# A change to a kernel

A Trainium2 kernel in Tile. Each change is traced through the code before it is run; then its result is given, and at the end why.

## The inputs

From the reference program:

~~~python
D_MODEL = 1024
BATCH = 1
SEQ = 512
DEPTH = 1
PLE_DIM = 256
EPS = 1e-6
GLA_HEADS = 4
GLA_DK = D_MODEL // 2 // GLA_HEADS
GLA_DV = D_MODEL // GLA_HEADS
GLA_RANK = 16
GLA_TAU = 16.0
GLA_CHUNK = 64
GLA_QK_W = GLA_HEADS * GLA_DK
GLA_V_W = GLA_HEADS * GLA_DV
ATT_GROUPS = ((128, 1), (512, 4), (2048, 16))
ATT_HEADS_PER_GROUP = 4
ATT_HEAD_DIM = 128
N_ATT_GROUPS = len(ATT_GROUPS)
N_ATT_HEADS = N_ATT_GROUPS * ATT_HEADS_PER_GROUP
ATT_W = ATT_HEADS_PER_GROUP * ATT_HEAD_DIM
ATT_BLOCK = 128
REL_BUCKETS = 32
REL_MAX_DIST = 2048
D_FF = 4 * D_MODEL
NEG_INF = -1e30
SPLIT_SIZES = (GLA_QK_W, GLA_QK_W, GLA_V_W, GLA_V_W, GLA_RANK,
               N_ATT_GROUPS * 3 * ATT_W, 2 * D_MODEL)
IN_COLS = sum(SPLIT_SIZES)
kernel_name = "hybrid_gla_dilated_attn_gated_block"
_drawn_inputs = setup_inputs
def setup_inputs(seed: int = 0) -> dict:
    key = jax.random.key(seed)
    ks = jax.random.split(key, 20)
    def nrm(k, shape, scale):
        return jax.random.normal(k, shape, jnp.float32) * scale
    return {
        "x": nrm(ks[0], (BATCH, SEQ, D_MODEL), 1.0),
        "p": nrm(ks[1], (DEPTH, BATCH, SEQ, PLE_DIM), 1.0),
        "ln1": 1.0 + nrm(ks[2], (DEPTH, D_MODEL), 0.02),
        "w_in": nrm(ks[3], (DEPTH, D_MODEL, IN_COLS), D_MODEL ** -0.5),
        "w_a2": nrm(ks[4], (DEPTH, GLA_RANK, GLA_QK_W), GLA_RANK ** -0.5),
        "b_a": nrm(ks[5], (DEPTH, GLA_QK_W), 0.1),
        "gla_gn": 1.0 + nrm(ks[6], (DEPTH, GLA_V_W), 0.02),
        "w_o_gla": nrm(ks[7], (DEPTH, GLA_V_W, D_MODEL), GLA_V_W ** -0.5),
        "w_o_attn": nrm(ks[8], (DEPTH, ATT_W, D_MODEL), ATT_W ** -0.5),
        "w_out": nrm(ks[9], (DEPTH, D_MODEL, D_MODEL), D_MODEL ** -0.5),
        "ln2": 1.0 + nrm(ks[10], (DEPTH, D_MODEL), 0.02),
        "w_mlp1": nrm(ks[11], (DEPTH, D_MODEL, D_FF), D_MODEL ** -0.5),
        "w_mlp2": nrm(ks[12], (DEPTH, D_FF, D_MODEL), D_FF ** -0.5),
        "ln3": 1.0 + nrm(ks[13], (DEPTH, D_MODEL), 0.02),
        "w_pp": nrm(ks[14], (DEPTH, PLE_DIM, D_MODEL), PLE_DIM ** -0.5),
        "w_pg": nrm(ks[15], (DEPTH, D_MODEL, D_MODEL), D_MODEL ** -0.5),
        "rel_bias": nrm(ks[16], (REL_BUCKETS, N_ATT_HEADS), 0.5),
        "ln_f": 1.0 + nrm(ks[17], (D_MODEL,), 0.02),
    }
def setup_inputs(seed=0):
    import zlib
    import numpy as np
    out = dict(_drawn_inputs(seed))
    spreads = {}
    factors = {'ln1': 4.029,
     'b_a': 3.896,
     'gla_gn': 8.0,
     'ln2': 12.282,
     'ln3': 200.0,
     'ln_f': 23.689,
     'rel_bias': 2.988,
     'p': 8.0,
     'w_pp': 8.0,
     'w_pg': 8.0}
    for name, (base, spread) in spreads.items():
        noise = np.random.default_rng([zlib.crc32(name.encode()), seed]).standard_normal(out[name].shape)
        drawn = base * np.exp(spread * noise) if base else spread * noise
        out[name] = __import__('jax').numpy.asarray(drawn.astype(out[name].dtype))
    for name, factor in factors.items():
        out[name] = (out[name] * factor).astype(out[name].dtype)
    return out
~~~

## The kernel

This version passes the check below. Parts that the changes do not touch are left out, as marked.

~~~python
import math
from contextlib import ExitStack
import numpy as np
import concourse.bass as bass
import concourse.tile as tile
from concourse import mybir
from concourse._compat import with_exitstack
F32 = mybir.dt.float32
F32R = mybir.dt.float32r
I32 = mybir.dt.int32
AF = mybir.ActivationFunctionType
OP = mybir.AluOpType
AX = mybir.AxisListType
PSUM = bass.MemoryType.PSUM
DRAM = bass.MemoryType.DRAM
P = 128
T = 512
D = 1024
KC = D // P
EPS = 1e-6
NEG = -1e30
HD_SCALE = 128 ** -0.5
NS = 4
GQ, GK, GV, GR, GHA, ATT, GATE = 0, 512, 1024, 2048, 3072, 3088, 7696
def att_col(g, which):
    return ATT + (g * 3 + which) * 512
QUADS = ("quad", "quadh", "quadt", "quadw", "quadk")
TIGHTS = ("og",)
CHAINED = ("r", "gb", "ga", "og", "wo")
MLP2 = (("A11", 0), ("S1", 0), ("A11", 1), ("A11", 2), ("S2", 0), ("S1", 1), ("A11", 3), ("S4", 0), ("S2", 1), ("S1", 2),
        ("A12", 0), ("S4", 1), ("S2", 2), ("S1", 3), ("A12", 1), ("S4", 2), ("S2", 3), ("A12", 2), ("S3", 0), ("S4", 3),
        ("S3", 1), ("S3", 2), ("S3", 3), ("A12", 3), ("A22", 0), ("A22", 1), ("A22", 2), ("A22", 3))
XOF = {"A11": "B11", "S1": "T1", "S2": "T2", "S4": "B22", "A12": "B21", "S3": "T3", "A22": "T4"}
SEVEN = (0, 1, 2, 3)
STORED = tuple(("S1", c) for c in SEVEN) + (("S3", 0), ("S3", 1))
def weight_units():
    u = []
    def fm(name, src, col, n, row=0):
        for j in range(n):
            u.append((f"{name}.{j}", "fm", src, row, col + j * P))
    def quad(name, src, col, kind="quad", chunk=0):
        for m, k in ((0, 0), (1, 0), (1, 1), (0, 1)):
            u.append((f"{name}.A{m + 1}{k + 1}", kind, src, 2 * chunk + k, col + m * (256 if kind == "quadt" else P)))
    def quadk(name, src, cs):
        for m, k in ((0, 0), (1, 0), (1, 1), (0, 1)):
            for i in range(2):
                u.append((f"{name}.A{m + 1}{k + 1}.{i}", "quadk", src, (4 * k + 2 * i) * P, cs[m]))
    def quadw(name, src, cs, chunk=0):
        for m, k in ((0, 0), (1, 0), (1, 1), (0, 1)):
            for i in range(2):
                u.append((f"{name}.A{m + 1}{k + 1}.{i}", "quadw", src, 4 * chunk + 2 * i + k, cs[m]))
# ... lines 52 to 64 left out
    quadw("r", "w_in", (GR, GR + 512))
    quadw("gb", "w_in", (GATE + D, GATE + D + 512))
    quadw("ga", "w_in", (GATE, GATE + 512))
    quadk("og", "w_o_gla", (0, 512))
    u.append(("pp0.0", "tm", "w_pp", 0, 0))
    quadk("wo", "w_out", (0, 512))
    u.append(("pp1.0", "tm", "w_pp", 0, 512))
    for q in range(8):
        quad(f"m1q{q}", "w_mlp1", q * 512, "quadh")
    for c in SEVEN:
        quadw(f"m2c{c}", "w_mlp2", (0, 512), c)
    quadk("pg", "w_pg", (0, 512))
    return u
UNITS = weight_units()
UNIT = {u[0]: i for i, u in enumerate(UNITS)}
STAGES = (("A11", "B11", "a"), ("S1", "T1", "c"), ("A22", "T4", "d"), ("S2", "T2", "a"), ("A12", "B21", "b"),
          ("S4", "B22", "c"), ("S3", "T3", "a"))
BEGIN = {0: (((0, 0), "a"),), 1: (((1, 1), "c"),), 2: (((1, 0), "d"),), 3: (((0, 1), "a"),)}
END = {4: (((0, 0), "b"),), 5: (((0, 1), "c"),), 6: (((1, 1), "a"), ((1, 0), "a"))}
WIDE = (("A11", "B11", "a"), ("S1", "T1", "c"), ("S2", "T2", "a"), ("A12", "B21", "b"), ("S3", "T3", "a"),
        ("S4", "B22", "c"), ("A22", "T4", "a"))
TIGHT = tuple(WIDE[i] for i in (0, 1, 3, 2, 4, 5, 6))
BEGINS = {"A11": ((0, 0), "a"), "S1": ((1, 1), "c"), "S2": ((0, 1), "a")}
ENDS = {"A12": ((0, 0), "b"), "S3": ((1, 1), "a"), "S4": ((0, 1), "c"), "A22": ((1, 0), "a")}
LATE = tuple(WIDE[i] for i in (0, 1, 2, 5, 4, 3, 6))
SUMS = {"S1": ("A21", "A22"), "S4": ("A12",), "S3": ("A11", "A21")}
def wide_order(name):
    return LATE if name == "pg" else TIGHT if name in TIGHTS else WIDE
def operand_order():
    names = []
    for name, kind, *_ in UNITS:
        if name == f"m2c{SEVEN[0]}.A11.0":
            names += [f"m2c{c}.{a}.{i}" for a, c in MLP2 for i in range(2)]
        elif name.startswith("m2c"):
            continue
        elif kind not in QUADS:
            names.append(name)
        elif name.endswith("A11"):
            names += [f"{name[:-3]}{a}" for a, _, _ in STAGES]
        elif name.endswith("A11.0"):
            names += [f"{name[:-5]}{a}.{i}" for a, _, _ in wide_order(name[:-6]) for i in range(2)]
    return names
def operand_kind(name):
    if name not in UNIT:
        q, _, what = name.partition(".")
        name = f"{q}.A11{what[2:]}"
    return UNITS[UNIT[name]][1]
OPERANDS = operand_order()
OPERAND = {n: i for i, n in enumerate(OPERANDS)}
EARLY = {}
def early():
    after_wide = False
    for n, i in OPERAND.items():
        q, _, what = n.partition(".")
        if what == "S1":
            EARLY.setdefault(max(i - (4 if after_wide else 6), 0), []).append((n, f"{q}.A21", f"{q}.A22"))
            after_wide = False
        elif q.startswith("m2c") and (what[:2], int(q[3:])) in STORED:
            continue
        elif q == "pg" and what[:2] in SUMS:
            EARLY.setdefault(i - 4, []).append((n.replace("S4", "E4"), *(f"pg.{a}.{what[3:]}" for a in SUMS[what[:2]])))
        elif what[:3] == "S1." and q.startswith("m2c"):
            EARLY.setdefault(i - 3, []).append((n, f"{q}.A21.{what[3:]}", f"{q}.A22.{what[3:]}"))
        elif what[:3] == "S3." and q.startswith("m2c"):
            EARLY.setdefault(i - 3, []).append((n, f"{q}.A11.{what[3:]}", f"{q}.A21.{what[3:]}"))
        elif what[:3] == "S1.":
            EARLY.setdefault(i - 4, []).append((n, f"{q}.A21.{what[3:]}", f"{q}.A22.{what[3:]}"))
            after_wide = True
        elif what[:3] == "S3.":
            EARLY.setdefault(i - (5 if q in CHAINED else 2), []).append((n, f"{q}.A11.{what[3:]}", f"{q}.A21.{what[3:]}"))
early()
C_LN2, C_LN3, C_BA, C_GN, C_LN1, C_LO, C_N = 0, 8, 16, 20, 28, 36, 38
W0, W12 = 384, 256
NU, NW, PIECE, WAYS = 68, 5, 8, 2
GOPS, LAG = 4, 3
RESTS3 = {(0, 1): 1, (1, 1): 1, (0, 0): 1, (1, 0): 5}
SPARE = {"q2": 2, "v12": 3, "gk": 2, "gv": 2, "m1q4": 3, "m1q5": 2, "m1q6": 2}
PAD, SHIFT = 128, 32
NRAW = 8
LAST = 256
NWARM = 8
@with_exitstack
def block_kernel(ctx, tc, xT, x, ws, pT, wts, wha, wa2, vec, lnf, rel, onehot, ident_d, mask_d, out):
    nc = tc.nc
    V, S, TE, SY, GP = nc.vector, nc.scalar, nc.tensor, nc.sync, nc.gpsimd
    xtok = x
    const = ctx.enter_context(tc.tile_pool(name="const", bufs=1))
    st = ctx.enter_context(tc.tile_pool(name="st", bufs=2))
    wst = ctx.enter_context(tc.tile_pool(name="wst", bufs=NRAW))
    wsp = ctx.enter_context(tc.tile_pool(name="wsp", bufs=1))
    ar = ctx.enter_context(tc.tile_pool(name="ar", bufs=NU))
    mm = ctx.enter_context(tc.tile_pool(name="mm", bufs=4, space=PSUM))
    sm = ctx.enter_context(tc.tile_pool(name="sm", bufs=4, space=PSUM))
    dr = ctx.enter_context(tc.tile_pool(name="dr", bufs=1, space=DRAM))
    ctx.enter_context(tc.manual_schedule())
    def u32(name="u"):
        return ar.tile([P, T], F32, tag="u", name=name)
    def u32r(name="ur"):
        return ar.tile([P, T], F32R, tag="u", name=name)
    def mmt():
        return mm.tile([P, T], F32, tag="mm", name="mmt")
    def smt():
        return sm.tile([P, T], F32, tag="sm", name="smt")
    side, later = [], []
    pace, since, together, ways = [2048], [0], [1], [WAYS]
    def step(columns=None):
        if later:
            later.pop(0)()
        since[0] += columns or together[0] * pace[0]
        n = min(together[0], len(side))
        if n and since[0] >= n * pace[0]:
            since[0] = (since[0] - n * pace[0]) % pace[0]
            for _ in range(n):
                g = side.pop(0)
                if next(g, "end") != "end":
                    side.insert(min(ways[0] - 1, len(side)), g)
    def drain():
        while side or later:
            step()
    ready, raw = {}, {}
    done = [-4]
    def load(name):
        w = wst.tile([P, 1024], F32, tag="w", name="w")
        SY.dma_start(w, stored[name] if name in stored else wts[UNIT[name]])
        return w
    def prepare(i):
        name = OPERANDS[i]
        if i % SPARE.get(name.partition(".")[0], len(OPERANDS) + 1) == 1:
            next(spare[0], None)
        for n, a, *others in EARLY.get(i, ()):
            w = raw[n] = load(a)
            for b in others:
                GP.dma_start(w, wts[UNIT[b]], accum_op=OP.add)
        if name in UNIT or name in stored:
            raw[name] = load(name)
    stored = {}
    def store(name):
        q, _, what = name.partition(".")
        a, b = ("A21", "A22") if what[1] == "1" else ("A11", "A21")
        t = stored[name] = dr.tile([P, 1024], F32, name=name.replace(".", "_"))
        SY.dma_start(t, wts[UNIT[f"{q}.{a}{what[2:]}"]])
        def accumulate():
            GP.dma_start(t, wts[UNIT[f"{q}.{b}{what[2:]}"]], accum_op=OP.add, max_dma_last_dim=1024)
        return accumulate
    def stores():
        names = [f"m2c{c}.{op}.{i}" for op, c in STORED for i in range(2)]
        todo = [store(name) for name in names[:2]]
        yield
        for name in names[2:]:
            todo.append(store(name))
            yield
            todo.pop(0)()
            yield
        for f in todo:
            f()
            yield
    spare = [stores()]
    def sums(i):
        q, _, what = OPERANDS[i].partition(".")
        if q.startswith("m2c") or (q in CHAINED and what[:3] == "S4.") or (q in TIGHTS and what[:3] == "S2."):
            return
        elif what[:3] in ("S2.", "S4."):
            a, b = ("S1", "A11") if what[1] == "2" else ("S2", "E4" if q == "pg" else "A12")
            w = raw[OPERANDS[i]] = raw[f"{q}.{a}{what[2:]}"]
            V.tensor_tensor(w, w, raw[f"{q}.{b}{what[2:]}"], op=OP.add)
        elif what == "S2":
            w = raw[f"{q}.S2"] = raw[f"{q}.S1"]
            V.tensor_tensor(w, w, raw[f"{q}.A11"], op=OP.add)
            w = raw[f"{q}.S3"] = raw[f"{q}.A11"]
            GP.dma_start(w, wts[UNIT[f"{q}.A21"]], accum_op=OP.add)
        elif what == "S4":
            w = raw[f"{q}.S4"] = raw[f"{q}.S2"]
            V.tensor_tensor(w, w, raw[f"{q}.A12"], op=OP.add)
    def split_weights(tag, i, bufs):
        t = wsp.tile([P, 1024 + PAD], F32R, tag=tag, name=tag, bufs=bufs)
        o = SHIFT if operand_kind(OPERANDS[i]) in ("quad", "quadh", "quadt") else 0
        return t[:, o:o + 1024]
    def split_into(lo, x, hi, col):
        if col is None:
            V.tensor_tensor(lo, x, hi.bitcast(F32), op=OP.subtract)
        else:
            V.scalar_tensor_tensor(out=lo, in0=x, scalar=col, in1=hi.bitcast(F32), op0=OP.mult, op1=OP.subtract)
    def fetch(upto):
        while done[0] < min(upto, len(OPERANDS) - 1):
            i = done[0] = done[0] + 1
            if i >= 0:
# ... lines 251 to 254 left out
                q, _, what = OPERANDS[i].partition(".")
                for a, b, c in (("S1", "S2", "A11"), ("S2", "S4", "A12")):
                    if what[:3] == a + "." and (q.startswith("m2c") or (q in CHAINED and a == "S2") or q in TIGHTS):
                        w = raw[f"{q}.{b}{what[2:]}"] = raw[OPERANDS[i]]
                        GP.dma_start(w, wts[UNIT[f"{q}.{c}{what[2:]}"]], accum_op=OP.add)
            if 0 <= i + 1 < len(OPERANDS):
                w = raw[OPERANDS[i + 1]]
# ... lines 262 to 268 left out
    def weight(name, ahead=NW - 3):
        fetch(OPERAND[name] + ahead)
        return ready[name]
    def run(mms, n=PIECE, shared=False):
        for i in range(0, len(mms), n):
            for o, l, r, a, b in mms[i:i + n]:
                TE.matmul(o, lhsT=l, rhs=r, start=a, stop=b, skip_group_check=shared)
            step(n * r.shape[-1])
    def three(ps, pairs):
        res, n = [], len(pairs)
        for i, ((lh, ll), (rh, rl)) in enumerate(pairs):
            res += [(ps, lh, rh, i == 0, False), (ps, lh, rl, False, False), (ps, ll, rh, False, i == n - 1)]
        return res
    def cols(t, c):
        return t[0][:, c], t[1][:, c]
    def fm(name, rhs, off=0, w=None, ps=None, piece=PIECE):
        w = w or weight(name)
        ps = ps or mmt()
        run(three(ps, [(cols(w, slice(off + i * P, off + (i + 1) * P)), rhs[i]) for i in range(len(rhs))]), piece)
        return ps
    def tmaj(name, n, lhs, evac, tts=range(4), piece=PIECE, last=None, make=mmt, at=None):
# ... lines 290 to 292 left out
        for tt in tts:
# ... lines 294 to 296 left out
            if at:
                run(mms, piece)
                fetch(OPERAND[f"{name}.{n - 1}"] + at[tt])
            elif tt != last:
                run(mms, piece)
            else:
# ... lines 303 to 306 left out
    HT = T // 2
    def halves(t):
        return slice(t * HT, (t + 1) * HT)
    def strassen(name, xo, finish, tm=False, scale=1.0, extra=None):
        bank, sums = {}, {}
        def stage(op, xname, b):
# ... lines 313 to 317 left out
            for pr in range(4):
                xh, xl = xo(xname, pr)
                for n in range(2):
# ... lines 321 to 327 left out
                    for i, (l, r) in enumerate(three):
                        mms.append((o, l, r, fresh and not mms, pr == 3 and i == 2))
            run(mms, shared=True)
        def begin(c, b):
            def go():
                sums[c] = u32()
                S.activation(sums[c], bank[b], AF.Copy, scale=-scale if c[0] else scale)
            later.insert(0, go)
        def end(c, b):
            later.append(lambda: finish(*c, sums[c], bank[b]))
        for i, s in enumerate(STAGES):
            stage(*s)
            for c, b in BEGIN.get(i, ()):
                begin(c, b)
            for c, b in END.get(i, ()):
                end(c, b)
            if extra:
                extra(i)
    def wide(name, xo, finish, base=None, piece=3, extra=None, first=False, last=None):
        bank, sums = {}, {}
        def begin(m, t, n, b):
            def go():
                if base:
                    return base(m, t, n, bank[b][n], sums)
                sums[m, t, n] = u32()
                S.activation(sums[m, t, n], bank[b][n], AF.Copy, scale=-1.0 if m else 1.0)
            return go
        def end(m, t, n, b):
            return lambda: finish(m, t, n, sums.get((m, t, n)), bank[b][n])
        for i, (op, xname, b) in enumerate(wide_order(name)):
            fresh = b not in bank
            if fresh:
                bank[b] = [smt() if b == "b" else mmt() for _ in range(2)]
            def products(n, pr, v=slice(0, 512)):
                wh, wl = weight(f"{name}.{op}.{pr // 2}")
                xh, xl = xo(xname, pr)
                c, r = slice(n * P, (n + 1) * P), slice((pr % 2) * 512 + v.start, (pr % 2) * 512 + v.stop)
                return [(bank[b][n][:, v], l[:, c], w[:, r], fresh and not pr and not k, pr == 3 and k == 2)
                        for k, (l, w) in enumerate(((xh, wh), (xl, wh), (xh, wl)))]
            if last and op == "A22":
                last(products, bank[b])
                break
            begins = [begin(*BEGINS[op][0], n, BEGINS[op][1]) for n in range(2)] if op in BEGINS else []
            if name in TIGHTS and op in ("S2", "S3"):
                for n in range(2):
                    for pr in range(4):
                        run(products(n, pr), piece, shared=True)
                    later[0:0] = begins[n:n + 1]
            else:
                for pr in range(4):
                    run(products(0, pr) + products(1, pr), piece, shared=True)
                later[0:0] = begins
            if op in ENDS:
                (m, t), d = ENDS[op]
                ends = [end(m, t, n, d) for n in range(2)]
                if first:
                    later[0:0] = ends
                else:
                    later.extend(ends)
            if extra:
                extra(i)
    def add(m, out, s, ps, scale=1.0):
        if scale == 1.0:
            V.tensor_tensor(out, s, ps, op=OP.subtract if m else OP.add)
        else:
            V.scalar_tensor_tensor(out=out, in0=ps, scalar=-scale if m else scale, in1=s, op0=OP.mult, op1=OP.add)
    def split_hi(x, col=None):
        hi = u32r()
        if col is None:
            S.activation(hi, x, AF.Copy)
        else:
            S.activation(hi, x, AF.Copy, scale=col)
        return hi
    def split_lo(x, hi, col=None):
        lo = u32r()
        split_into(lo, x, hi, col)
        return hi, lo
    def split(x, col=None):
        return split_lo(x, split_hi(x, col), col)
    def split_later(x, res, j):
        def first():
            hi = split_hi(x)
            later.append(lambda: res.__setitem__(j, split_lo(x, hi)))
        later.append(first)
    def rsqrt(r, ms, n):
        v = st.tile([P, n], F32, tag=f"rv{n}", name="rv", bufs=4)
        V.tensor_scalar(v, ms, EPS, None, op0=OP.add)
        GP.tensor_tensor(r, v, mh[:, 0:n], op=OP.pow)
    def square(x):
        t = u32()
        S.activation(t, x, AF.Square, scale=1.0 / 32.0)
        return t
    def rms_tok(acc, squared=False):
        ps = smt()
        for i in range(4):
            TE.matmul(ps[:, i:i + 1], lhsT=acc[:, i * P:(i + 1) * P], rhs=ones[:, 0:1], start=True, stop=True)
        r = const.tile([P, 4], F32, name="rtok", bufs=3)
        if squared:
            V.tensor_scalar(r, ps[:, 0:4], EPS, None, op0=OP.add)
            V.reciprocal(r, r)
        else:
            rsqrt(r, ps[:, 0:4], 4)
        return r
    def rms_gen(acc, res, wait=0, gap=0, squared=False):
# ... lines 432 to 445 left out
        bc = const.tile([P, T], F32, tag="rstd", name="rstd", bufs=1)
# ... lines 447 to 449 left out
    mh = const.tile([P, 4], F32, name="mh")
    V.memset(mh, -0.5)
    warm = const.tile([P, 4], F32, name="warm")
    cv = const.tile([P, C_N], F32, name="cv")
# ... lines 454 to 463 left out
    ident = const.tile([P, P], F32, name="ident")
    SY.dma_start(ident, ident_d)
    whs = const.tile([P, KC, 32], F32, name="whs")
    SY.dma_start(whs, wha)
    ones = const.tile([P, P], F32, name="ones")
    GP.memset(ones, 1.0)
    ones_r = const.tile([P, P], F32R, name="ones_r")
# ... lines 471 to 508 left out
    mask = const.tile([P, P], I32, name="mask")
    WB = W0 + 2 * W12
    bias0, bias12 = [], []
    xn, xs, tx = [], [None] * KC, {}
    def renorm():
        for j in range(KC + 1):
            if j < KC:
                t = u32()
                V.scalar_tensor_tensor(out=t, in0=xr[j], scalar=cv[:, C_LN1 + j:C_LN1 + j + 1], in1=norm1[1],
                                       op0=OP.mult, op1=OP.mult)
                xn.append((t, split_hi(t)))
            if j:
                xs[j - 1] = split_lo(*xn[j - 1])
            yield
    def minus(o, a, b):
        V.scalar_tensor_tensor(out=o, in0=a, scalar=-1.0, in1=b, op0=OP.mult, op1=OP.subtract)
    def xsums():
        t1, t2, t3, t4 = ([u32(), u32()] for _ in range(4))
        def x(g, p, k, t):
            return xn[4 * g + 2 * p + k][0][:, halves(t)]
        def sums(f):
            for g in range(2):
                for p in range(2):
                    f(g, p, halves(p))
                yield
        def splits(name, ts):
            his = [split_hi(ts[0]), split_hi(ts[1])]
            yield
            for g in range(2):
                tx[name, g] = split_lo(ts[g], his[g])
            yield
# ... lines 540 to 558 left out
    def xs_op(name, pr):
        if name == "T3":
            return cols(xs[2 * pr], halves(1))
        if name in ("B11", "B21", "B22"):
            return cols(xs[2 * pr + int(name[1]) - 1], halves(int(name[2]) - 1))
        return cols(tx[name, pr // 2], halves(pr % 2))
    def setup():
# ... lines 566 to 593 left out
        c_dram = dr.tile([4, WB], F32, name="c_dram")
# ... lines 595 to 604 left out
        cb_dram = dr.tile([4, P, WB], F32, name="cb_dram")
# ... lines 606 to 610 left out
            def band(o, w):
                return bass.AP(tensor=base.tensor, offset=base.offset + o + 127, ap=[[WB - 1, P], [1, w]])
# ... lines 613 to 619 left out
    def cm(ap):
        return ap.rearrange("p (m c) -> p c m", c=4)
    def c3(ap):
        return ap.rearrange("p (c m) -> p c m", c=4)
    def qk0_evac(ps, scale):
        o = u32()
        V.scalar_tensor_tensor(out=o, in0=ps, scalar=scale, in1=norm1[1], op0=OP.mult, op1=OP.mult)
        return o
    def qk_cls(name, scale):
        res = []
        for j in range(4):
            o, ps = u32(), fm(f"{name}.{j}", xs)
            S.activation(c3(o), cm(ps), AF.Copy, scale=scale)
            res.append(o)
        return res
    def heads(name, scale, cls=False):
        res = [u32() for _ in range(4)]
        def finish(m, t, s, ps):
            for n in range(2):
                o, a, b = res[2 * n + m], s[:, halves(n)], ps[:, halves(n)]
                if cls:
                    o, a, b = c3(o)[:, :, t * 64:(t + 1) * 64], cm(a), cm(b)
                else:
                    o = o[:, halves(t)]
                add(m, o, a, b, scale)
        strassen(name, xs_op, finish, scale=scale)
        return res
    def values(name):
        res = {}
        def finish(m, t, s, ps):
            add(m, s, s, ps)
            res[m, t] = s
        strassen(name, xs_op, finish, tm=True)
        return res
    def whole(m, s, ps):
        if s is None:
            s = u32()
            S.activation(s, ps, AF.Copy, scale=-1.0 if m else 1.0)
        else:
            add(m, s, s, ps)
        return s
    def values_parts(name, res):
        def finish(m, t, n, s, ps):
            s = whole(m, s, ps)
            if m:
                res[m, 2 * t + n] = s
            else:
                split_later(s, res, (m, 2 * t + n))
        wide(name, xs_op, finish)
    def values_cls(name):
        v_dram = [dr.tile([T, 512], F32, name=f"v{m}_dram") for m in range(2)]
        res, left = [[], []], [8]
        def finish(m, t, n, s, ps):
            s, r = whole(m, s, ps), (2 * t + n) * P
            def put():
                S.dma_start(v_dram[m][r:r + P, :], s)
                left[0] -= 1
            later.append(put)
        def back():
            while left[0]:
                yield
            yield
            for m in range(2):
                for c in range(4):
                    v = u32()
                    GP.dma_start(v, v_dram[m].rearrange("(m c) f -> c m f", c=4)[c])
                    res[m].append(v)
                yield
# ... lines 688 to 700 left out
        def exps():
            for a, s in ((0, n0), (1, 0)):
                S.activation(q3[:, a, s:], q3[:, a, s:], AF.Exp, bias=nm[:, col + a:col + a + 1],
                             accum_out=sums[:, col + a:col + a + 1])
        later.append(exps)
    st12 = const.tile([P, 2, 16], F32, name="st12")
    st0 = const.tile([P, 2, 16], F32, name="st0")
    sn = const.tile([P, 2, 16], F32, name="sn")
    p12, p0, sn_done = [], [], []
    def scores12():
# ... lines 711 to 727 left out
        s_dram = dr.tile([8, T], F32, name="s_dram")
# ... lines 729 to 740 left out
    def scores0():
        for h in range(4):
            pss = [smt() for _ in range(2)]
            for b in (1, 2, 3, 0):
                a, lo = b % 2, 0 if b else P
                TE.matmul(pss[b // 2][:, a * 256 + lo:a * 256 + 256], lhsT=q0[h][:, b * P:(b + 1) * P],
                          rhs=k0[h][:, (b - 1) * P + lo:(b + 1) * P], start=True, stop=True)
            for bp in range(2):
                yield
                pr = u32()
                softmax(pss[bp], P if bp == 0 else 0, bias0[h], st0[:, 0, :], st0[:, 1, :], h * 4 + bp * 2, pr)
                p0.append(pr)
    cn0 = const.tile([P, 16], F32, name="cn0")
    cc = const.tile([P, 4, 4], F32, name="cc")
    def weights():
        def small(name):
            return st.tile([P, 16], F32, tag=name, name=name, bufs=1)
# ... lines 758 to 780 left out
        k_dram = dr.tile([4, T], F32, name="k_dram")
# ... lines 782 to 786 left out
    def v0_tile(b, h):
        c = b % 2 * 256 + h % 2 * P
        return v0[h // 2, b // 2][:, c:c + P]
    def pv(h):
        hs = slice(h * P, (h + 1) * P)
        def scaled(pr, col, lo):
            for a in range(2):
                V.tensor_scalar(pr[:, a * 256 + lo[a]:a * 256 + 256], pr[:, a * 256 + lo[a]:a * 256 + 256],
                                col[a], None, op0=OP.mult)
# ... lines 796 to 860 left out
    def v8(ap):
        return ap.rearrange("p (n c) -> p n c", c=64)
    ons_ = [None] * 4
    def mm3(o, l, lc, r, start, stop):
        for i, (a, b) in enumerate(((0, 0), (0, 1), (1, 0))):
            TE.matmul(o, lhsT=l[a][:, lc], rhs=r[b], start=start and i == 0, stop=stop and i == 2)
    def gla(h):
# ... lines 868 to 879 left out
        dec = st.tile([P, 8], F32, tag=f"dec{h}", name="dec", bufs=1)
        dab = st.tile([P, 4], F32, tag=f"dab{h}", name="dab", bufs=1)
# ... lines 882 to 956 left out
        for half in range(2):
            sq.append(st.tile([P, 2], F32, tag="gsq", name="gsq", bufs=4))
            r.append(st.tile([P, 2], F32, tag="grs", name="grs", bufs=4))
            on.append(u32())
        def outs(half):
            po.append(smt())
            for a in range(2):
                p = 2 * half + a
                c = slice(p * P, (p + 1) * P)
                o = po[half][:, a * 256:(a + 1) * 256]
                mm3(o, atr, c, vh[p], True, p == 0)
                if p:
                    mm3(o, qps, c, (ss[p][:, 0:256], ss[p][:, 256:512]), False, True)
        def sums(half):
            for a in range(2):
                c = slice(a * 256, (a + 1) * 256)
                S.activation(on[half][:, c], po[half][:, c], AF.Square, scale=1.0 / 16.0,
                             accum_out=sq[half][:, a:a + 1])
        def scaled(half):
            for a in range(2):
                c = slice(a * 256, (a + 1) * 256)
                S.activation(on[half][:, c], po[half][:, c], AF.Copy, scale=r[half][:, a:a + 1])
# ... lines 979 to 992 left out
    def gla_late(h):
        while h and gla_steps[h - 1] < 7:
            yield
        for _ in gla(h):
            gla_steps[h] += 1
            yield
# ... lines 999 to 1022 left out
    class Parts:
        def __init__(self, blk):
            self.blk, self.raw, self.op = blk, {}, {}
# ... lines 1026 to 1044 left out
        def splits(self, ops, lag=1):
            his, n = {}, len(ops)
            def step(i):
                def go():
                    if 0 < i <= n:
                        his[ops[i - 1]] = split_hi(self.raw[ops[i - 1]])
                    if i > lag:
                        o = ops[i - lag - 1]
                        self.op[o] = split_lo(self.raw[o], his[o])
                    if i < n:
                        self.sum(*ops[i])
                return go
            return [step(i) for i in range(n + lag + 1)]
        def get(self, name, pr):
            return cols(self.op[name, pr // 2], halves(pr % 2))
    def turned(src, blk, m, t, col=None, make=smt):
        banks = []
        def turn():
            for g in range(2):
                banks.append(make())
                for p in range(2):
                    for n in range(2):
                        i = 2 * g + p
                        TE.transpose(banks[g][:, p * 256 + n * P:p * 256 + (n + 1) * P],
                                     src[m, t, n][:, i * P:(i + 1) * P], ident)
        def copies(g):
            def go():
                o = blk[m, t, g] = u32()
                if col is None:
                    S.activation(o, banks[g], AF.Copy)
                else:
                    for p in range(2):
                        c = col + 4 * m + 2 * g + p
                        S.activation(o[:, halves(p)], banks[g][:, halves(p)], AF.Copy, scale=cv[:, c:c + 1])
            return go
# ... lines 1080 to 1109 left out
    def slower():
        pace[0] = 4096
        yield
    side.append(slower())
    side.extend(gla_late(h) for h in range(4))
    values_parts("gv", gv)
    pace[0] = 3072
    y_dram = dr.tile([KC, P, T], F32, name="y_dram")
    def evac_oa(j):
        def put(tt, ps):
            y = u32()
            S.activation(y, ps, AF.Copy)
            S.dma_start(y_dram[4 * j + tt], y)
        return lambda tt, ps: later.append(lambda: put(tt, ps))
    for j in range(2):
        tmaj(f"oa{j}", 2, lambda k, tt: cols(oa[k], slice(tt * P, (tt + 1) * P)), evac_oa(j), at=((1, 1, 2, 2), (1, 2, 2, 3))[j])
    def rest():
        pass
    rg, tb, ga = {}, {}, {}
    def silu(m, t, n, s, ps):
        s = whole(m, s, ps)
        def act():
            g = u32()
            S.activation(g, s, AF.Sigmoid)
            def mult():
                V.tensor_tensor(s, s, g, op=OP.mult)
                rg[m, 2 * t + n] = s
            later.append(mult)
        later.append(act)
    def sigmoid(res):
        def finish(m, t, n, s, ps):
            if s is None:
                o = u32()
                S.activation(o, ps, AF.Sigmoid, scale=-1.0)
                res[m, t, n] = o
            else:
                add(m, s, s, ps)
                def act():
                    S.activation(s, s, AF.Sigmoid)
                    res[m, t, n] = s
                later.append(act)
        return finish
    DONE = [(0, 0), (1, 1), (0, 1), (1, 0)]
# ... lines 1153 to 1167 left out
    def og_operands():
        for i, f in enumerate(gparts.splits([(x, g) for _, x, _ in wide_order("og") for g in range(2)])):
            while i // 2 >= limit[0] or len(gla_done) < (2 if i < 4 else 4):
                yield
            f()
            yield
# ... lines 1174 to 1177 left out
    def faster(i):
        if i == 1:
            pace[0], ways[0] = 1536, 2
    wide("gb", xs_op, sigmoid(tb), extra=faster)
    def room(i):
        if i >= 4:
            limit[0] += 1
# ... lines 1185 to 1192 left out
    def og_op(name, pr):
        while (name, 1) not in gparts.op:
            step()
        return gparts.get(name, pr)
    def arrange(m, t, src, blk, parts, names, rests, col=None):
        if (m, t) == (1, 1):
            if src is mixed:
                later.extend(lambda k=k: pt.__setitem__(k, split(pt[k])) for k in range(2))
            return
        later.extend([rest] * rests[m, t] + turned(src, blk, m, t, col))
        if t:
            later.extend(turned(src, blk, 1, 1, col))
        later.extend(parts.splits([(name, g) for name in names[m, t] for g in range(2)], LAG))
# ... lines 1206 to 1208 left out
    def onto_mix(m, t, n, s, ps):
# ... lines 1210 to 1216 left out
        if n:
            for i in range(2):
                later.append(lambda i=i: V.tensor_tensor(mixed[m, t, i], mixed[m, t, i], tb[m, t, i], op=OP.add))
            arrange(m, t, mixed, mblk, mparts, {(0, 0): ["B11"], (0, 1): ["T1", "T2"], (1, 0): ["B21", "T3", "B22", "T4"]},
                    {(0, 0): 12, (0, 1): 7, (1, 0): 9})
    wide("og", og_op, onto_mix, piece=2, first=True)
    pp_dram = dr.tile([2 * 4, P, T], F32, name="pp_dram")
    def embed(j, make):
        def evac(tt, ps):
            y = u32()
            S.activation(y, ps, AF.Copy)
            SY.dma_start(pp_dram[4 * j + tt], y)
        weight(f"pp{j}.0", 2)
        tmaj(f"pp{j}", 1, lambda k, tt: cols(pt[k], slice(tt * P, (tt + 1) * P)), evac, piece=1, make=make)
    embed(0, smt)
    x2, norm2, pps = {}, [], []
    def x_rows(m, t, n):
        r = (2 * t + n) * P
        return xtok[r:r + P, m * 512:(m + 1) * 512]
    def begin_x(m, t, n, ps, sums):
        o = sums[m, t, n] = x2[m, t, n] = u32()
        S.activation(o, ps, AF.Copy, scale=-1.0 if m else 1.0)
        GP.dma_start(o, x_rows(m, t, n), accum_op=OP.add)
    for n in range(2):
        x2[1, 0, n] = u32()
        GP.dma_start(x2[1, 0, n], x_rows(1, 0, n))
    def stats():
        for _ in range(16):
            yield
        ss = const.tile([P, 8], F32, name="ss1")
# ... lines 1247 to 1250 left out
        r, n = (const.tile([P, 4], F32, name=name) for name in ("r2", "n2"))
        V.scalar_tensor_tensor(out=r, in0=ss[:, 0:4], scalar=EPS, in1=ss[:, 4:8], op0=OP.add, op1=OP.add)
        V.reciprocal(r, r)
        V.tensor_scalar(n, r, -1.0, None, op0=OP.mult)
        norm2.extend([r, n])
    blk = {}
    xparts = Parts(blk)
    def onto_x(m, t, n, s, ps):
        add(m, x2[m, t, n], x2[m, t, n], ps)
        if n:
            arrange(m, t, x2, blk, xparts, {(0, 0): ["B11"], (0, 1): ["T1", "T2"], (1, 0): ["T4", "B21", "B22", "T3"]},
                    {(0, 0): 8, (0, 1): 7, (1, 0): 5}, C_LN2)
    def mix_op(name, pr):
        while (name, 1) not in mparts.op:
            step()
        return mparts.get(name, pr)
    wide("wo", mix_op, onto_x, base=begin_x, piece=2, first=True)
    embed(1, mmt)
    side.append(stats())
    hb, hx, second = {}, {}, []
    def x1_op(name, pr):
        while (name, 1) not in xparts.op:
            step()
        return xparts.get(name, pr)
    def quad(q):
        def finish(m, t, s, ps):
            add(m, s, s, ps)
            def positive():
                V.tensor_scalar(s, s, 0.0, None, op0=OP.max)
            def act():
                S.activation(s, s, AF.Square)
                hb[q, m, t] = s
            later.extend([positive, act])
        strassen(f"m1q{q}", x1_op, finish, extra=between(q))
    def between(q):
        def extra(i):
            if q == 7 and i == 1:
                side.append(hid_operands())
        return extra
    def hid_operands():
        def less(o, a, b):
            V.tensor_tensor(o, a, b, op=OP.subtract)
        ts = {}
        for op, c in MLP2:
            name = XOF[op]
            while len(hx) >= 6 and not second:
                yield
            while not all((2 * c + g, k, t) in hb for g in range(2) for k in range(2) for t in range(2)):
                yield
            b11, b12, b21, b22 = ([hb[2 * c + g, k, t] for g in range(2)] for k in range(2) for t in range(2))
            src = {"B11": b11, "B21": b21, "B22": b22}.get(name)
            if src is None:
                if name == "T1":
# ... lines 1304 to 1306 left out
                for g in range(2):
                    if name == "T1":
                        less(src[g], b11[g], b12[g])
                    elif name == "T2":
                        minus(src[g], src[g], b22[g])
                    elif name == "T4":
                        minus(src[g], src[g], b21[g])
                    else:
# ... lines 1315 to 1326 left out
    x3, ss3 = {}, const.tile([P, 8], F32, name="ss3")
    def onto(m, t, n, ps):
        o, c = x2[m, t, n], 2 * t + n
        V.scalar_tensor_tensor(out=o, in0=ps, scalar=norm2[m][:, c:c + 1], in1=o, op0=OP.mult, op1=OP.add)
    blk3 = {}
    gate_parts = Parts(blk3)
    def final(m, t, n, ps, bank):
        x, c = x2[m, t, n], 4 * m + 2 * t + n
        def go():
            onto(m, t, n, ps)
            sq = u32()
            S.activation(sq, x, AF.Square, scale=1.0 / 32.0, accum_out=ss3[:, c:c + 1])
        later.append(go)
        if n:
            names = {(1, 1): ["B22"], (0, 0): ["B11", "T1", "T2", "T3"], (1, 0): ["B21", "T4"]}.get((m, t), [])
            later.extend([rest] * RESTS3[m, t] + turned(x2, blk3, m, t, C_LN3, bank))
            later.extend(gate_parts.splits([(name, g) for name in names for g in range(2)], LAG))
    def last_inputs():
        for i in range(8):
            t = u32()
            GP.dma_start(t, pp_dram[i])
            pps.append(t)
        for g in range(2):
            t = u32()
            GP.dma_start(t, lnf[:, g * 512:(g + 1) * 512].to_broadcast([P, 512]))
            lnb.append(t)
    def m2_seven():
        bank, s, u, w = {}, [], [], []
        of = {"A11": ("p", smt), "S1": ("c", smt), "S2": ("a", mmt), "S4": ("d", mmt), "A12": ("b", smt),
              "S3": ("x", mmt), "A22": ("x", mmt)}
        def p_done(n):
            s.append(u32())
            S.activation(s[n], bank["p"][n], AF.Copy)
        def a_done(n):
            u.append(u32())
            V.tensor_tensor(u[n], s[n], bank["a"][n], op=OP.add)
        def c_done(n):
            w.append(u32())
            V.tensor_tensor(w[n], u[n], bank["c"][n], op=OP.add)
        def onto_w(m):
            return lambda n: onto(m, 1, n, w[n])
        def onto_u(n):
            onto(1, 0, n, u[n])
        def onto_s(n):
            onto(0, 0, n, s[n])
        last = SEVEN[-1]
        after = {("A11", last): [p_done], ("S2", last): [a_done, c_done], ("A12", 2): [onto_w(0)], ("S4", last): [(0, 1, "d", smt)],
                 ("S3", 1): [onto_w(1)], ("S3", last): [(1, 1, "x", mmt)], ("A12", last): [onto_s, (0, 0, "b", smt), onto_u],
                 ("A22", last): [(1, 0, "x", smt)]}
        for op, c in MLP2:
            b, make = of[op]
# ... lines 1378 to 1380 left out
            for pr in range(4):
# ... lines 1382 to 1385 left out
                for n in range(2):
                    o = slice(n * P, (n + 1) * P)
                    for k, (l, v) in enumerate(((xh, wh), (xl, wh), (xh, wl))):
                        mms.append((bank[b][n], l[:, o], v[:, r], fresh and not pr and not k, pr == 3 and k == 2))
                run(mms, 3, shared=True)
            for f in after.get((op, c), ()):
                for n in range(2):
                    if callable(f):
                        later.append(lambda f=f, n=n: f(n))
                    else:
                        final(*f[:2], n, bank[f[2]][n], f[3])
            if (op, c) == ("S3", last):
                last_inputs()
    pace[0] = 4608
# ... lines 1400 to 1403 left out
    def norm3():
        r, n, v = (const.tile([P, 4], F32, name=n) for n in ("rt3", "nt3", "st3"))
        V.tensor_tensor(v, ss3[:, 0:4], ss3[:, 4:8], op=OP.add)
        rsqrt(r, v, 4)
        V.tensor_scalar(n, r, -1.0, None, op0=OP.mult)
        rt3.extend([r, n])
    later.append(norm3)
    def gate_op(name, pr):
        while (name, 1) not in gate_parts.op:
            step()
        return gate_parts.get(name, pr)
    ss2 = const.tile([P, 12], F32, name="ss2")
    sp2 = const.tile([P, 4], F32, name="sp2")
    fr = const.tile([P, 4], F32, name="fr")
    def gate(ps, n, tt):
        sg = u32()
        S.activation(sg[:, 0:n], ps[:, 0:n], AF.Sigmoid, scale=rt3[1][:, tt:tt + 1])
        return sg
    def gated(sg, i, c):
        n = c.stop - c.start
        V.tensor_tensor(sg[:, 0:n], sg[:, 0:n], pps[i][:, c], op=OP.mult)
        V.tensor_tensor(x2t[i][:, c], x2t[i][:, c], sg[:, 0:n], op=OP.add)
    def squares(sg, i, c, col):
        n = c.stop - c.start
        S.activation(sg[:, 0:n], x2t[i][:, c], AF.Square, scale=1.0 / 32.0, accum_out=ss2[:, col:col + 1])
    def scale_out(tt, col):
        V.tensor_scalar(sp2[:, tt:tt + 1], ss2[:, col:col + 1], sp2[:, tt:tt + 1], None, op0=OP.add)
        GP.tensor_tensor(fr[:, tt:tt + 1], sp2[:, tt:tt + 1], mh[:, 0:1], op=OP.pow)
        o = u32()
        S.activation(o, x2t[tt], AF.Copy, scale=fr[:, tt:tt + 1])
        (S if tt == 1 else SY).dma_start(out[tt * P:(tt + 1) * P, 0:512], o)
    def put(tt, c):
        n = c.stop - c.start
        o = u32()
        V.scalar_tensor_tensor(out=o[:, 0:n], in0=x2t[4 + tt][:, c], scalar=fr[:, tt:tt + 1], in1=lnb[1][:, c],
                               op0=OP.mult, op1=OP.mult)
        SY.dma_start(out[tt * P:(tt + 1) * P, 512 + c.start:512 + c.stop], o[:, 0:n])
    whole_row = slice(0, 512)
    def row_end(m, tt):
        if m:
            scale_out(tt, 4 + tt)
            put(tt, whole_row)
        else:
            V.tensor_scalar(sp2[:, tt:tt + 1], ss2[:, tt:tt + 1], EPS, None, op0=OP.add)
            V.tensor_tensor(x2t[tt], x2t[tt], lnb[0], op=OP.mult)
    def onto_rows(m, t, n, s, ps):
        add(m, s, s, ps)
        tt = 2 * t + n
        i = 4 * m + tt
        later.append(lambda: S.activation(s, s, AF.Sigmoid, scale=rt3[0][:, tt:tt + 1]))
        if n:
            for k in range(2):
                later.append(lambda k=k: gated(ss[i - 1 + k], i - 1 + k, whole_row))
                later.append(lambda k=k: squares(ss[i - 1 + k], i - 1 + k, whole_row, i - 1 + k))
            rows = [lambda k=k: row_end(m, tt - 1 + k) for k in range(2)]
            if m:
                held.extend(rows)
            else:
                later.extend(held + rows)
        ss[i] = s
    ss, held = {}, []
    parts = [slice(0, LAST), slice(LAST, 512)]
    def last_rows(products, bank):
        for n in range(2):
            for pr in range(4):
                run(products(n, pr), 2, shared=True)
            if n == 0:
                sg = gate(bank[0], 512, 0)
                later.insert(0, lambda: gated(sg, 4, whole_row))
                later.insert(1, lambda: squares(sg, 4, whole_row, 4))
                later.append(lambda: row_end(1, 0))
        sgs = [gate(bank[1][:, c], LAST, 1) for c in parts]
        while later:
            later.pop(0)()
        for k, c in enumerate(parts):
            gated(sgs[k], 5, c)
            if k:
                V.tensor_scalar(sp2[:, 1:2], ss2[:, 8:9], sp2[:, 1:2], None, op0=OP.add)
            squares(sgs[k], 5, c, 8 + k)
        scale_out(1, 9)
        for c in parts:
            put(1, c)
    wide("pg", gate_op, onto_rows, piece=2, first=True, last=last_rows)
def _bucket(n):
    max_exact = 16
    nf = np.maximum(n, 1).astype(np.float32)
    large = max_exact + (np.log(nf / max_exact) / np.log(2048 / max_exact) * 16).astype(np.int32)
    large = np.minimum(large, 31)
    return np.where(n < max_exact, n, large).astype(np.int32)
def _onehot():
    o = np.zeros((33, W0 + 2 * W12), np.float32)
    j = np.arange(W0)
    d = 255 - j
    row = np.where((d >= 0) & (d <= 128), _bucket(np.maximum(d, 0)), 32)
    o[row, j] = 1.0
    j = np.arange(W12)
    d = 127 - j
    b4 = _bucket(np.maximum(d, 0) * 4)
    o[np.where(d >= 0, b4, 32), W0 + j] = 1.0
    o[np.where((d >= 0) & (d % 4 == 0), b4, 32), W0 + W12 + j] = 1.0
    return o
def _layout(inputs):
    f = {k: np.asarray(v) for k, v in inputs.items()}
    src = {k: f[k][0] for k in ("w_in", "w_o_gla", "w_o_attn", "w_out", "w_mlp1", "w_mlp2", "w_pp", "w_pg")}
    wts = np.empty((len(UNITS), P, 1024), np.float32)
    for i, (_, kind, s, r, c) in enumerate(UNITS):
        w = src[s]
        if kind == "fm":
            a = w[r:r + D, c:c + P].reshape(8, P, P).transpose(1, 0, 2)
        elif kind in ("tm", "quadk"):
            a = w[r:r + 2 * P, c:c + 512].reshape(2, P, 512).transpose(1, 0, 2)
        elif kind == "quadw":
            a = w.reshape(-1, 2, P, w.shape[1])[r // 2 * 2:r // 2 * 2 + 2, r % 2, :, c:c + 512].transpose(1, 0, 2)
        elif kind == "quadt":
            a = w.reshape(4, 2, P, -1)[:, r, :, c:c + 256].transpose(1, 0, 2)
        else:
            a = w.reshape(2, 4, P, -1)[r] if kind == "quadh" else w[r // 2 * D:(r // 2 + 1) * D].reshape(4, 2, P, -1)[:, r % 2]
            a = a[..., c:c + 3 * P]
            a = np.stack([a[..., :P], a[..., 2 * P:]], axis=2).transpose(1, 0, 2, 3)
        wts[i] = a.reshape(P, 1024)
    wha = np.zeros((P, KC, 32), np.float32)
    wha[:, :, :16] = src["w_in"][:, GHA:GHA + 16].reshape(KC, P, 16).transpose(1, 0, 2)
    wha[:, :, 16:] = wha[:, :, :16]
    wa2 = np.tile(f["w_a2"][0], (8, 1))
    vec = np.concatenate([v.reshape(-1, P).T for v in (f["ln2"][0], f["ln3"][0],
                                                       f["b_a"][0], f["gla_gn"][0], f["ln1"][0])]
                         + [np.tile(np.repeat(np.float32([[0, 1], [1, -1]]), 16, axis=0), (4, 1))], axis=1)
    c = att_col(0, 0)
    start = src["w_in"][:, c:c + NS * P].reshape(KC, P, NS * P)
    return {
# ... lines 1534 to 1536 left out
        "pT": np.ascontiguousarray(f["p"][0, 0].T),
        "wts": wts,
        "wha": wha,
        "wa2": wa2,
# ... lines 1541 to 1547 left out
def kernel(**inputs):
# ... lines 1549 to 1552 left out
    for name, a in _layout(inputs).items():
        arrays[f"in_{name}_dram"] = a
        args.append(nc.dram_tensor(f"in_{name}_dram", a.shape, mybir.dt.from_np(a.dtype), kind="ExternalInput").ap())
    args.append(nc.dram_tensor("out_0_dram", (T, D), F32, kind="ExternalOutput").ap())
# ... lines 1557 to 1561 left out
~~~

## The check

Each version is built for the chip and then run in the instruction-level simulator with its race detector on. The run must end, and the outputs must be finite and agree with the reference within bounds. A version can fail by a data race, a semaphore race, a deadlock, NaN or inf, wrong values, a read of memory that it has not written, or a refusal by the build. The simulator fills memory that was never written with NaN and refuses most reads of bytes that still belong to an earlier tile. Tile gives a tile its slot at its first write; tiles of one tag take their slots in the order in which the code first writes them, while other ready work may be reordered; a deadlock over slots is found when the kernel is built.

## Change 1, to the kernel above

~~~diff
--- before.py
+++ after.py
@@ -25,8 +25,8 @@
 def att_col(g, which):
     return ATT + (g * 3 + which) * 512
 QUADS = ("quad", "quadh", "quadt", "quadw", "quadk")
-TIGHTS = ("og",)
-CHAINED = ("r", "gb", "ga", "og", "wo")
+TIGHTS = ("og", "pg")
+CHAINED = ("r", "gb", "ga", "og", "wo", "pg")
 MLP2 = (("A11", 0), ("S1", 0), ("A11", 1), ("A11", 2), ("S2", 0), ("S1", 1), ("A11", 3), ("S4", 0), ("S2", 1), ("S1", 2),
         ("A12", 0), ("S4", 1), ("S2", 2), ("S1", 3), ("A12", 1), ("S4", 2), ("S2", 3), ("A12", 2), ("S3", 0), ("S4", 3),
         ("S3", 1), ("S3", 2), ("S3", 3), ("A12", 3), ("A22", 0), ("A22", 1), ("A22", 2), ("A22", 3))
@@ -86,10 +86,8 @@
 TIGHT = tuple(WIDE[i] for i in (0, 1, 3, 2, 4, 5, 6))
 BEGINS = {"A11": ((0, 0), "a"), "S1": ((1, 1), "c"), "S2": ((0, 1), "a")}
 ENDS = {"A12": ((0, 0), "b"), "S3": ((1, 1), "a"), "S4": ((0, 1), "c"), "A22": ((1, 0), "a")}
-LATE = tuple(WIDE[i] for i in (0, 1, 2, 5, 4, 3, 6))
-SUMS = {"S1": ("A21", "A22"), "S4": ("A12",), "S3": ("A11", "A21")}
 def wide_order(name):
-    return LATE if name == "pg" else TIGHT if name in TIGHTS else WIDE
+    return TIGHT if name in TIGHTS else WIDE
 def operand_order():
     names = []
     for name, kind, *_ in UNITS:
@@ -121,8 +119,6 @@
             after_wide = False
         elif q.startswith("m2c") and (what[:2], int(q[3:])) in STORED:
             continue
-        elif q == "pg" and what[:2] in SUMS:
-            EARLY.setdefault(i - 4, []).append((n.replace("S4", "E4"), *(f"pg.{a}.{what[3:]}" for a in SUMS[what[:2]])))
         elif what[:3] == "S1." and q.startswith("m2c"):
             EARLY.setdefault(i - 3, []).append((n, f"{q}.A21.{what[3:]}", f"{q}.A22.{what[3:]}"))
         elif what[:3] == "S3." and q.startswith("m2c"):
@@ -191,10 +187,9 @@
         name = OPERANDS[i]
         if i % SPARE.get(name.partition(".")[0], len(OPERANDS) + 1) == 1:
             next(spare[0], None)
-        for n, a, *others in EARLY.get(i, ()):
+        for n, a, b in EARLY.get(i, ()):
             w = raw[n] = load(a)
-            for b in others:
-                GP.dma_start(w, wts[UNIT[b]], accum_op=OP.add)
+            GP.dma_start(w, wts[UNIT[b]], accum_op=OP.add)
         if name in UNIT or name in stored:
             raw[name] = load(name)
     stored = {}
@@ -224,7 +219,7 @@
         if q.startswith("m2c") or (q in CHAINED and what[:3] == "S4.") or (q in TIGHTS and what[:3] == "S2."):
             return
         elif what[:3] in ("S2.", "S4."):
-            a, b = ("S1", "A11") if what[1] == "2" else ("S2", "E4" if q == "pg" else "A12")
+            a, b = ("S1", "A11") if what[1] == "2" else ("S2", "A12")
             w = raw[OPERANDS[i]] = raw[f"{q}.{a}{what[2:]}"]
             V.tensor_tensor(w, w, raw[f"{q}.{b}{what[2:]}"], op=OP.add)
         elif what == "S2":
@@ -1426,9 +1421,10 @@
     def squares(sg, i, c, col):
         n = c.stop - c.start
         S.activation(sg[:, 0:n], x2t[i][:, c], AF.Square, scale=1.0 / 32.0, accum_out=ss2[:, col:col + 1])
-    def scale_out(tt, col):
+    def root(tt, col):
         V.tensor_scalar(sp2[:, tt:tt + 1], ss2[:, col:col + 1], sp2[:, tt:tt + 1], None, op0=OP.add)
         GP.tensor_tensor(fr[:, tt:tt + 1], sp2[:, tt:tt + 1], mh[:, 0:1], op=OP.pow)
+    def first_half(tt):
         o = u32()
         S.activation(o, x2t[tt], AF.Copy, scale=fr[:, tt:tt + 1])
         (S if tt == 1 else SY).dma_start(out[tt * P:(tt + 1) * P, 0:512], o)
@@ -1441,8 +1437,8 @@
     whole_row = slice(0, 512)
     def row_end(m, tt):
         if m:
-            scale_out(tt, 4 + tt)
-            put(tt, whole_row)
+            root(tt, 4 + tt)
+            later.append(lambda: both(tt))
         else:
             V.tensor_scalar(sp2[:, tt:tt + 1], ss2[:, tt:tt + 1], EPS, None, op0=OP.add)
             V.tensor_tensor(x2t[tt], x2t[tt], lnb[0], op=OP.mult)
@@ -1461,6 +1457,9 @@
             else:
                 later.extend(held + rows)
         ss[i] = s
+    def both(tt):
+        first_half(tt)
+        put(tt, whole_row)
     ss, held = {}, []
     parts = [slice(0, LAST), slice(LAST, 512)]
     def last_rows(products, bank):
@@ -1480,7 +1479,8 @@
             if k:
                 V.tensor_scalar(sp2[:, 1:2], ss2[:, 8:9], sp2[:, 1:2], None, op0=OP.add)
             squares(sgs[k], 5, c, 8 + k)
-        scale_out(1, 9)
+        root(1, 9)
+        first_half(1)
         for c in parts:
             put(1, c)
     wide("pg", gate_op, onto_rows, piece=2, first=True, last=last_rows)
~~~

### Trace

1. Hunks in order.
 - `TIGHTS` and `CHAINED` gain `"pg"`. This touches the operand order, the order of products in `wide`, the `wst` tiles and the PSUM banks `a`, `b`, `c`.
 - `LATE` and the dict `SUMS` go. `wide_order("pg")` becomes `TIGHT`.
 - `early()` loses its pg branch, so the E4 tiles go.
 - `prepare` unpacks exactly three names per entry.
 - `sums(i)` loses the E4 alternative.
 - `scale_out` splits into `root` (`sp2`, `fr`) and `first_half` (one `u` tile, one output DMA).
 - `row_end(1, tt)` calls `root` and appends `both(tt)`.
 - `both` is new: `first_half` then `put`.
 - `last_rows` calls `root(1, 9)` and `first_half(1)`.

2. Orders by hand. `WIDE` is A11, S1, S2, A12, S3, S4, A22. The old `LATE` (0,1,2,5,4,3,6) is A11, S1, S2, S4, S3, A12, A22. `TIGHT` (0,1,3,2,4,5,6) is A11, S1, A12, S2, S3, S4, A22. Operand names come from the same `wide_order`, so loads and products agree. A22 stays last, so `last and op == "A22"` still fires at the end.

3. Do the weights arrive under their names? Let k be the index of pg.A11.0. S1.0 and S1.1 sit at k+2 and k+3, with early entries at k-2 and k-1. S3.0 and S3.1 sit at k+8 and k+9; being in `CHAINED` they are loaded at k+3 and k+4. Each entry is now a 3-tuple, which fits `for n, a, b in`. S2 is made by `w = raw[f"{q}.{b}{what[2:]}"] = raw[OPERANDS[i]]` plus an accumulating DMA of A11, because `q in TIGHTS`. S4 comes from S2 plus A12 in the same way. `sums` returns early for both, so nothing is added twice. S1.0's tile lives until S4.0 at k+10. New `wst` tiles from k-2 on are S1.0, an m2 weight, S1.1, an m2 weight, A11.0, A11.1, S3.0, S3.1, A12.0, A12.1, A22.0, A22.1. The m2 and A11 tiles are spent early, which leaves room in eight slots, and the pattern is that of `og`. The lines of `fetch` that convert the weights are left out; the printed half raises no fault.

4. Does an accumulation bank get overwritten before its copy is taken? Bank `a` takes A11, S2, S3, A22, and `c` takes S1, S4. A11's begins go to the head of `later` and are popped in the steps of S1, before S2. S1's begins pop during A12, before S4 touches `c`. S2 runs n=0 first; its begin for n=0 pops during the products of n=1. The begin for n=1 is inserted next and pops at the first step of S3, which is then writing `a[0]`; `a[1]` is written only after S3's n=0 finishes. S3's ends go to the head and pop during S4, before A22. Each copy precedes the next write in code order, and the tracked dependencies hold that order.

5. Do the right-hand parts exist when asked for? B21 is now needed third. `gate_op` runs `while (name, 1) not in gate_parts.op: step()`. The entries of `final(1, 0, ...)` were appended before pg began, so B21 is reached. T2 and T3 precede it in the queue; T2 simply lives longer, as does B22.

6. Could that exhaust the 68 `u` slots? A generous count is x2 8, `pps` 8, `lnb` 2, turned blocks 8, hi and lo of seven names by two groups 28, sums 6, plus a few raw sums and temporaries. That is about 65, with B11 and T1 halves already freed by then. Part of `sum` is left out, so the total is not exact, but no cycle appears. Bank `b` gets its slots at its first write, after B21's transposes have been emitted and their copies queued and popped, so the four `sm` banks close too.

7. Row ends, with real numbers. `ENDS` fire in the new order A12 (0,0), S3 (1,1), S4 (0,1). In `onto_rows` at n=1:
 - A12: m=0, tt=1. `later.extend(held + rows)` with `held` empty queues `row_end(0,0)`, `row_end(0,1)`. These write `sp2[:,0]` and `sp2[:,1]`.
 - S3: m=1, tt=3. `held.extend(rows)` makes held = `row_end(1,2)`, `row_end(1,3)`.
 - S4: m=0, tt=3. `later.extend(held + rows)` queues `row_end(1,2)`, `row_end(1,3)`, `row_end(0,2)`, `row_end(0,3)`.

8. Who has written `sp2[:, 2:3]` when `row_end(1,2)` runs? It calls `root(2, 6)`: `V.tensor_scalar(sp2[:, tt:tt + 1], ss2[:, col:col + 1], sp2[:, tt:tt + 1], None, op0=OP.add)`, whose pointer scalar is `sp2[:,2]`. The only writer that does not itself read it is `V.tensor_scalar(sp2[:, tt:tt + 1], ss2[:, tt:tt + 1], EPS, None, op0=OP.add)` in `row_end(0,2)`, two entries behind in the queue. `sp2` is created by `const.tile([P, 4], ...)` with no memset, and every line from there to `wide("pg", ...)` is printed. Under `LATE`, S4's (0,1) ended before S3's (1,1), so columns 2 and 3 were written before the held rows ran. Now they are not. The order is code order on VectorE, so no schedule rescues it.

9. Consequence. The never-written column holds NaN, `root` adds it, and `GP.tensor_tensor(fr[:, tt:tt + 1], ...)` takes its power into `fr[:,2]`. `row_end(0,2)` later rewrites `sp2`, but `fr` is not recomputed, and `both(2)` scales rows 256 to 383 by NaN. Column 3 goes the same way.

10. Remaining places. `both(tt)` is appended behind `row_end(0, tt)`, so `x2t[tt]` already carries `lnb[0]` when `first_half` reads it. `both` is defined before `wide` runs. In `last_rows`, `while later` runs each queued `both`. `root(1, 9)` reads `sp2[:,1]`, written by `row_end(0,1)`, and `ss2[:,9]`, written by `squares(sgs[1], 5, c, 9)`. These hold.

11. Weighing. Slots, banks and weights follow the pattern of `og`. The row tail depended on (0,1) ending before (1,1), and `TIGHT` reverses that. The first fault expected, certain on every order, is the read of the unwritten `sp2[:, 2:3]` in `root(2, 6)`; the same event may be reported through the NaN it brings. The forecast is a failure by a read of never-written memory, with NaN the nearest alternative label.

Verdict before the run: it reads memory that it has not written, or goes out of bounds (chance of passing: 4 in 100).

### Result

The version read memory that it had not written, or went out of bounds.

~~~text
RuntimeError: Attempt to read data for sbuf tensor sp2_9273 (id: 1553) accessed memory that's uninitialized
~~~

## Trying a fix

Steps 7 to 9 found this fault: `sp2_9273` is the `sp2` tile, whose column 2 `root(2, 6)` reads before `row_end(0, 2)` fills it. The repair must queue the m=0 rows of S4 ahead of the held m=1 rows; the `TIGHT` order itself can stay.

~~~diff
--- before.py
+++ after.py
@@ -1456,5 +1456,5 @@
                 held.extend(rows)
             else:
-                later.extend(held + rows)
+                later.extend(rows + held)
         ss[i] = s
     def both(tt):
~~~

At A12 `held` is empty, so columns 0 and 1 are unchanged. At S4 the queue becomes `row_end(0,2)`, `row_end(0,3)`, `row_end(1,2)`, `row_end(1,3)`, so columns 2 and 3 are written before `root` reads them, and both `both` calls follow. The squares precede all four. No tile or queue entry is added, and the build has already accepted the slots. What remains is a race or wrong values behind the first error, which looks unlikely. Chance of passing: 90 in 100.

The patched version passed the check.

The pass confirms the cure: in `later`, the first writes of columns 2 and 3 of `sp2` now stand ahead of their readers. Nothing of the change is given up; the held rows only wait behind two more entries. "The repair must queue" is too strong: any order with each column's `row_end(0, tt)` before its `row_end(1, tt)` would serve. The message names no column. The patched version was not run on a chip.

## Why change 1 failed

The deciding rule comes from the code, and the run agrees with it: `row_end(0, tt)` makes the first write of its `sp2` column, so it has to stand in `later` before `row_end(1, tt)`.

The passing kernel had the same `held + rows`. `LATE` protected it by ending S4 before S3 and releasing `held` only at A12.

A chip would be harmed (not run): `fr` for rows 256 to 511 would be computed from leftover bytes, without the first half's mean square and `EPS`, and never recomputed.

The trace in hindsight. The forecast was right. Step 8 decided it, by asking who writes `sp2[:, 2:3]` before `root(2, 6)`. Step 7's queue recounts correctly, as do step 3's operand positions and step 9's rows 256 to 383. Step 3 left the conversion in `fetch` open, and step 6 rested on an estimate of about 65 of 68 slots with `sum` partly left out. The patched version keeps the same orders, weights and slots and passes, so the check finds no fault in either.

To carry over. When a change reorders the products whose ends queue deferred work, replay the queue with the new order and check that each statistics column, such as those of `sp2`, gets its first write before the entry that reads it as an operand.
